# A change to a kernel

A Trainium2 kernel in raw Bass. Each change is traced through the code before it is run; then its result is given, and at the end why.

## The inputs

From the reference program:

~~~python
D_MODEL = 1024
BATCH = 1
SEQ = 256
DEPTH = 1
D_MIX = 2 * D_MODEL
ML_HEADS = 4
ML_DV = D_MODEL // ML_HEADS
ML_DQK = ML_DV // 2
ML_QK = ML_HEADS * ML_DQK
ML_WIDTH = ML_HEADS * ML_DV
SSM_WIDTH = D_MIX - ML_WIDTH
SSM_HEADDIM = 64
SSM_HEADS = SSM_WIDTH // SSM_HEADDIM
SSM_GROUPS = 4
SSM_STATE = 128
SSM_CONV_DIM = SSM_WIDTH + 2 * SSM_GROUPS * SSM_STATE
CONV_K = 5
CHUNK = 128
N_EXPERTS = 64
TOP_K = 8
N_EXPERT_GROUPS = 8
TOPK_GROUPS = 4
D_EXPERT = D_MODEL // 4
ROUTED_SCALE = 2.5
MOE_BLOCK = 512
LN_EPS = 1e-5
RMS_EPS = 1e-5
ALPHA = (2 * DEPTH) ** 0.25
BETA = (8 * DEPTH) ** -0.25
IN_SIZES = (ML_QK, ML_QK, ML_WIDTH, ML_WIDTH, 2 * ML_HEADS, 2 * ML_HEADS, SSM_WIDTH, SSM_CONV_DIM, 2 * SSM_HEADS)
IN_SCALES = (D_MODEL ** -0.5,) * 8 + (0.1 * D_MODEL ** -0.5,)
IN_SPLITS = tuple(int(s) for s in np.cumsum(IN_SIZES)[:-1])
D_IN_PROJ = sum(IN_SIZES)
kernel_name = 'hymba_mlstm_mamba2_moe_encoder_block'
~~~

The reference program's inputs, by name, type and shape:

~~~text
x: float32 [1, 256, 1024]
w_in: float32 [1, 1024, 6192]
ml_i_bias: float32 [1, 8]
ml_f_bias: float32 [1, 8]
ml_norm_w: float32 [1, 1024]
conv_w: float32 [1, 5, 2048]
conv_b: float32 [1, 2048]
dt_bias: float32 [1, 32]
a_log: float32 [1, 32]
d_skip: float32 [1, 16]
ssm_norm_w: float32 [1, 1024]
w_out: float32 [1, 2048, 1024]
ln1_g: float32 [1, 1024]
ln1_b: float32 [1, 1024]
w_router: float32 [1, 1024, 64]
router_bias: float32 [1, 64]
w_exp_gate: float32 [1, 64, 1024, 256]
w_exp_up: float32 [1, 64, 1024, 256]
w_exp_down: float32 [1, 64, 256, 1024]
w_sh_gate: float32 [1, 1024, 256]
w_sh_up: float32 [1, 1024, 256]
w_sh_down: float32 [1, 256, 1024]
ln2_g: float32 [1, 1024]
ln2_b: float32 [1, 1024]
~~~

## The kernel

This version passes the check below. Parts that the changes do not touch are left out, as marked.

~~~python
from contextlib import ExitStack
import concourse.bass as bass
from concourse import mybir
F32 = mybir.dt.float32
F32R = mybir.dt.float32r
BF16 = mybir.dt.bfloat16
I32 = mybir.dt.int32
ALU = mybir.AluOpType
ACT = mybir.ActivationFunctionType
AX_X = mybir.AxisListType.X
P = 128
D = 1024
S = 256
T = S // P
KD = D // P
H = 4
DV = D // H
# ... lines 18 to 25 left out
E = 64
# ... lines 27 to 33 left out
R = P // 2
# ... lines 35 to 95 left out
def build(nc, a, out):
    ctx = ExitStack()
    with ctx:
        def sem(name):
            return ctx.enter_context(nc.semaphore(name))
# ... lines 101 to 118 left out
        bank = [ctx.enter_context(nc.psum_tensor(f"bank{i}", [P, 512], F32)) for i in range(8)]
# ... lines 120 to 220 left out
        stat = small("stat", [P, 8, 6])
        mv = small("mv", [P, 8, 2])
        vv = small("vv", [P, 5, 16])
# ... lines 224 to 227 left out
        before = small("before", [P, P], BF16)
# ... lines 229 to 244 left out
        s_out = sem("s_out")
# ... lines 246 to 292 left out
        var_ready = sem("var_ready")
        sqrt_done = sem("sqrt_done")
        y_ready = sem("y_ready")
        h_ready = sem("h_ready")
        logit_ready = sem("logit_ready")
        score_ready = sem("score_ready")
        gates_done = sem("gates_done")
        h_part0 = sem("h_part0")
        rest_ready = sem("rest_ready")
        eid_ready = sem("eid_ready")
        need_ready = sem("need_ready")
        chosen_ready = sem("chosen_ready")
        h_rest0 = sem("h_rest0")
        h_part1 = sem("h_part1")
        h_part2 = sem("h_part2")
        sh_gu = sem("sh_gu")
        sel_bf = sem("sel_bf")
        rank_ready = sem("rank_ready")
        gate_parts = sem("gate_parts")
        s_pool = sem("s_pool")
        onehot_ready = sem("onehot_ready")
        gather_ready = sem("gather_ready")
        gathered = sem("gathered")
        slotT_ready = sem("slotT_ready")
        slotT_read = sem("slotT_read")
        gu_ready = sem("gu_ready")
        silu_done = sem("silu_done")
        hidden_ready = sem("hidden_ready")
        hidT_ready = sem("hidT_ready")
        hidT_read = sem("hidT_read")
        down_ready = sem("down_ready")
        down_piece = sem("down_piece")
        yhi_piece = sem("yhi_piece")
        ylo_piece = sem("ylo_piece")
        moe_first = sem("moe_first")
        yhi_ready = sem("yhi_ready")
        ylo_ready = sem("ylo_ready")
# ... lines 330 to 336 stand in the diff
        CPAIR, VSTEP, OSTEP, ZSTEP = 1, 13, 17, 21
        ZROWS = ((ZSTEP, ZSTEP + 1), (ZSTEP + 2,), (ZSTEP + 3,), ())
        ZUNIT = ZSTEP - CPAIR
        M_COL, M_COL2, M_ST, M_CB, M_XS, M_Y, M_SQ, M_H = 0, 1, 2, 6, 10, 14, 18, 20
        MIXED = ((SPLIT_K // 2 + 1, SPLIT_K // 2 + 1), (SPLIT_K // 2 + 2, SPLIT_K // 2 + 3))
        assert MIXED[1][1] == OUNITS
        SRC = {(d, t): [b for b, (bd, _, bt, _) in enumerate(BLOCKS) if (bd, bt) == (d, t)]
               for d in range(2) for t in range(T)}
        FIRST_B = STATIC_B + PER * LOOP0 + EXTRA // 2 + T
        TURN_B = 2 * PER
        assert FIRST_B % 2 == 1
        C0 = 4 * LOOP0
        narrow = [(4 * r, 4) for r in range(LOOP0)]
        wide = [[(NARROW + 4 * r + 2 * i, 2) for i in range(2)] for r in range(LOOP0)]
        static = [(2 * b, 2) for b in range(STATIC_B)]
        BATCHES = [*static[0:2], narrow[0], *static[2:4]]
        for r in range(1, LOOP0):
            BATCHES += [narrow[r], *wide[r - 1]]
        BATCHES += wide[LOOP0 - 1]
        BATCHES[SHARED_B:SHARED_B] = [(None, 1)] * T
        TURN = []
        for r in range(2):
            TURN += [(NARROW + C0 + EXTRA + 4 * r + 2 * i, 2) for i in range(2)] + [(C0 + 4 * r, 4)]
        assert len(BATCHES) == FIRST_B and len(TURN) == TURN_B
        def static_at(b, turn):
            return turn is None and b in STATIC_AT
        def shared(b, turn):
            return b - SHARED_B if turn is None and SHARED_B <= b < SHARED_B + T else None
        def routed(b, turn):
            if turn is not None:
                return turn * TURN_B + (FIRST_B - T + b)
            return b - min(max(b - SHARED_B, 0), T)
        def column(b, turn):
            if turn is None and b < FIRST_B:
                return BATCHES[b][0]
            if turn is None:
# ... lines 373 to 394 left out
        def take(turn, b, whole):
            nonlocal c
            for i, third in enumerate(whole):
# ... lines 398 to 438 left out
        ln2 = place[LN2_AT].rearrange("p (i n) -> p i n", i=2)
        ytmp = place[RESULT].rearrange("p (t n) -> p t n", t=T)
# ... lines 441 to 443 left out
        def _(sp):
            for i in range(FIRST):
                k = slice(i * KD // FIRST, (i + 1) * KD // FIRST)
# ... lines 447 to 478 left out
            def load_batch(b, turn):
# ... lines 480 to 500 left out
                for part in (1, 2):
                    for half in range(2):
                        c = slice(half * D, (half + 1) * D)
# ... lines 504 to 511 left out
                for piece in range(2):
                    c = slice(piece * 256, (piece + 1) * 256)
                    for q in range(w):
# ... lines 515 to 517 left out
                        sp.dma_start(dst, src).then_inc(last_piece if piece == 0 else full[i], 16)
# ... lines 519 to 524 left out
            load_first(14)
            sp.wait_ge(ssm_ready, 4)
            load_first(13)
            sp.wait_ge(decay_exp, FAMS * NB)
            load_first(15)
            sp.wait_ge(y_ready, 1)
            load_first(16)
            load_first(19)
            for u in range(4):
                sp.wait_ge(mix_used, u + 1)
                load_first(u)
            load_first(12)
            sp.wait_ge(y_ssm, G)
            load_first(17)
            sp.wait_ge(mix_used, 5)
            load_first(4)
            sp.wait_ge(mix_used, OUNITS)
            for u in range(5, RING_U):
                load_first(u)
            sp.wait_ge(h_ready, 2 * T)
            load_first(10)
            sp.wait_ge(logit_ready, T)
            load_first(9)
            sp.wait_ge(misc_ready, M_H + 4)
            sp.wait_ge(h_part2, 2 * T)
            load_first(11)
            load_first(18)
            sp.wait_ge(eid_ready, 1)
            load_batch(BETWEEN, None)
            for c in range(PLACES, PARTS * STATIC):
                load_first(c)
            for b in range(STATIC_AT[-1] + 1, FIRST_B):
                load_batch(b, None)
            n_turns = sp.value_load(rounds[0:1, 0:1], min_val=1, max_val=6)
            with sp.Fori(0, n_turns) as j:
                for b in range(TURN_B):
# ... lines 561 to 571 stand in the diff
            nc.gpsimd.memset(xpad[:, :, 0:2], 0.0).then_inc(pads_ready, 1)
            nc.gpsimd.memset(xpad[:, :, S + 2:S + 4], 0.0).then_inc(pads_ready, 1)
            nc.gpsimd.memset(onesb[:], 1.0).then_inc(pads_ready, 1)
            pool.wait_ge(proj_ready, 2)
            pool.dma_start(identb[:], a["ident"]).then_inc(s_mask, 16)
            pool.dma_start(negm[:], a["negm"]).then_inc(s_mask, 16)
            pool.dma_start(chan[:], a["chan"]).then_inc(s_vec, 16)
            pool.dma_start(rbias[:], a["rbias"].to_broadcast([P, E])).then_inc(s_vec, 16)
            pool.dma_start(nrm, a["nrm"].to_broadcast([P, D])).then_inc(s_vec, 16)
            pool.dma_start(before[:], a["before"]).then_inc(s_vec, 16)
            pool.wait_ge(row_ready, 1)
            pool.dma_start(rows_hbm.rearrange("o d r t -> (o d r) t"), row_t).then_inc(rows_out, 16)
            pool.wait_ge(rows_out, 16)
            pool.wait_ge(s_mask, 32)
            def decay_rows(fam):
                i = ROWS_AT[fam]
                r0 = ML0 if fam == 0 else 4 * (fam - 1)
                pool.dma_start(rows[i], rows_hbm[:, :, r0:r0 + 4, :].to_broadcast([P, 2, 4, S])
                               ).then_inc(rows_full[i], 16)
                pool.wait_ge(rows_full[i], 16 * ROWS_AT[:fam + 1].count(i))
                for d, t in ((0, 0), (0, 1), (1, 0), (1, 1)):
                    c = rows[i][:, d, :, t * P:(t + 1) * P]
                    nc.gpsimd.tensor_tensor(c if d == t else masked[i][:, d, :, :], c,
                                            negm[:, d:d + 1, :].to_broadcast([P, 4, P]),
                                            ALU.add).then_inc(rows_masked, 1)
            decay_rows(0)
            pool.wait_ge(decay_exp, NB)
            nc.gpsimd.memset(ones, 1.0).then_inc(consts_ready, 1)
            decay_rows(1)
            pool.wait_ge(misc_ready, M_XS + 4)
            decay_rows(2)
            pool.wait_ge(weight_ready, NB)
            pool.dma_start(at(O_ST, T * D), a["x"]).then_inc(s_late, 16)
            for fam in range(3, FAMS):
                pool.wait_ge(decay_exp, (fam - 1) * NB)
                decay_rows(fam)
# ... lines 608 to 611 left out
            for g in range(G):
                pool.wait_ge(sq_done, g + 1)
                nc.gpsimd.tensor_tensor(zT[:, 2 * g, :], zT[:, 2 * g, :], zT[:, 2 * g + 1, :], ALU.add
                                        ).then_inc(sq_sum, 1)
            pool.wait_ge(misc_ready, M_SQ + 2)
            pool.dma_start(wr, a["wr"]).then_inc(s_wr, 16)
            nc.gpsimd.iota(iota, [[1, M]], base=1, channel_multiplier=0,
                           allow_small_or_imprecise_dtypes=True).then_inc(consts_ready, 1)
            halves = [slice(0, 512), slice(512, D)]
            for half in range(2):
                c = halves[half]
                pool.wait_ge(h_part0, 1 + half)
                nc.gpsimd.tensor_tensor(h_rest[:, c], h[:, 0, c], h_part[0][:, 0, c], ALU.subtract).then_inc(h_rest0, 1)
            for half in range(2):
                c = halves[half]
                pool.wait_ge(h_part1, 1 + half)
                nc.gpsimd.tensor_tensor(h_part[2][:, 0, c], h_rest[:, c], h_part[1][:, 0, c], ALU.subtract
                                        ).then_inc(h_part2, 1)
            pool.wait_ge(var_ready, 3)
            pool.dma_start(pk, a["pk"]).then_inc(s_pk, 16)
            pool_chain = [0]
            def pool_link(ins):
                ins.then_inc(s_pool, 1)
                pool_chain[0] += 1
                pool.wait_ge(s_pool, pool_chain[0])
            def gate_split(parts, rest, src):
                pool_link(nc.gpsimd.tensor_copy(parts[:, :, :, 0], src))
                pool_link(nc.gpsimd.tensor_tensor(rest, src, parts[:, :, :, 0], ALU.subtract))
                pool_link(nc.gpsimd.tensor_copy(parts[:, :, :, 1], rest))
                nc.gpsimd.tensor_tensor(parts[:, :, :, 2], rest, parts[:, :, :, 1], ALU.subtract
                                        ).then_inc(gate_parts, 1)
            pool.wait_ge(need_ready, 1)
            for t in range(T):
                nc.gpsimd.tensor_scalar(gate[:, t, :], gate[:, t, :], need[:, 1, t:t + 1], ROUTED_SCALE / ALPHA, ALU.mult,
                                        ALU.mult).then_inc(gates_done, 1)
            pool.wait_ge(gates_done, T)
# ... lines 648 to 653 stand in the diff
                if n == 2:
                    pe.wait_ge(gate_read, 1)
                elif n > 2:
                    pe.wait_ge(proj_evac, n - 2)
            def misc(m):
                if m >= 2:
                    pe.wait_ge(misc_evac, m - 1)
                return bank[4 + m % 2]
            def project_unit(n):
                bank_free(n)
                u = n - 1
                if u == 0:
                    pe.wait_ge(s_first, 16)
                else:
                    pe.wait_ge(unit_full[u % RING_U], 16 * (u // RING_U + 1))
                w = unit[u % RING_U]
                for j in range(2):
                    if u == 0 and j == 1:
                        pe.wait_ge(unit_full[0], 16)
                    for k in range(KD):
                        if u < CUNITS or u >= ZUNIT:
                            wk = w[:, (j * KD + k) * P:(j * KD + k + 1) * P]
                            xk = xT[:, k, :]
                        else:
                            wk = xT[:, k, j * P:(j + 1) * P]
                            xk = w[:, k * S:(k + 1) * S]
                        mm = nc.tensor.matmul(bank[n % 2][:, j * S:(j + 1) * S], wk, xk,
                                              start=(k == 0), stop=(k == KD - 1))
                        if j == 1 and k == KD - 1:
                            mm.then_inc(proj_ready, 1)
            for k in range(KD):
                if k % (KD // FIRST) == 0:
                    pe.wait_ge(s_gatew[k // (KD // FIRST)], 32)
                mm = nc.tensor.matmul(bank[0][:, 0:S], wgi[:, k, :], xT[:, k, :],
                                      start=(k == 0), stop=(k == KD - 1))
            mm.then_inc(proj_ready, 1)
            for n in range(CPAIR, CPAIR + 4):
                project_unit(n)
            for n in range(CPAIR + 4, CPAIR + 8):
                project_unit(n)
                if n == CPAIR + 4:
# ... lines 695 to 697 left out
                    for i, src in enumerate((g_tr, g_sp)):
# ... lines 699 to 703 left out
                    for i, src in enumerate((col_d, col_o)):
# ... lines 705 to 735 left out
            for t in range(T):
                for hd in range(H):
# ... lines 738 to 744 left out
                    for d in range(2):
# ... lines 746 to 749 left out
                        for j, b in enumerate(SRC[d, t]):
# ... lines 751 to 755 left out
            for g in range(G):
# ... lines 757 to 767 left out
                for c in range(2):
                    ps = bank[6 + g % 2][:, c * S:(c + 1) * S]
                    for d, s, first, last in ((0, 0, True, False), (0, 1, False, False),
                                              (1, 0, False, False), (1, 1, False, True)):
                        for i in range(2):
                            j = 2 * c + i
                            rows_i = slice(i * HP, (i + 1) * HP)
# ... lines 775 to 860 left out
            for half in range(2):
                c = slice(half * 512, (half + 1) * 512)
# ... lines 863 to 866 left out
            for half in range(2):
                c = slice(half * 512, (half + 1) * 512)
# ... lines 869 to 951 left out
            def batch(b, turn, v):
# ... lines 953 to 961 left out
                rows = [slice(q * m, (q + 1) * m) for q in range(w)]
# ... lines 963 to 981 left out
                for k in range(KD):
# ... lines 983 to 1000 left out
                    if k == 4 and t_all is None:
# ... lines 1002 to 1010 left out
                        cols = slice(c, c + w) if turn is None else bass.ds(c, w)
# ... lines 1012 to 1057 left out
                            c = half * D + f * 512
                            mm = nc.tensor.matmul(bank[4 + 2 * t_all + half][:, :], phhT[:, f, :],
                                                  place[at_q[2][0]][:, c:c + 512], start=False, stop=False,
                                                  skip_group_check=True)
                    if t_all != 0:
                        mm.then_inc(free[at_q[2][0]], 1)
                    return
                down(bank[2], 0, 512).then_inc(down_ready, 1)
                if first:
                    pe.wait_ge(tokT_read, 2)
                if not closes(b, turn):
                    down(bank[3], D, 512, last=True)
                if closes(b, turn):
                    pe.wait_ge(last_piece, (turn + 1) * (16 * LAST))
                    down(bank[0], D, 256).then_inc(down_piece, 1)
                if flushes(b, turn):
                    pe.wait_ge(ylo_ready, n * 2 + 1)
                    for t in range(T):
                        scatter(t, v, (0,)).then_inc(moe_first, 1)
                if closes(b, turn):
                    for q in range(w):
                        pe.wait_ge(signal(b, turn, 2, q), landed(b, turn, 2, q))
                    down(bank[3], D + 256, 256, last=True)
                    pe.wait_ge(ylo_piece, turn + 1)
            for b in range(FIRST_B):
                batch(b, None, b % 2)
            n_turns = pe.value_load(rounds[0:1, 0:1], min_val=1, max_val=6)
            with pe.Fori(0, n_turns) as j:
                for b in range(TURN_B):
                    batch(b, j, (FIRST_B + b) % 2)
            for piece in range(2):
                if piece:
                    pe.wait_ge(ylo_ready, n_turns * (2 * TURN_B) + 2 * (FIRST_B - T))
                c = slice(piece * 256, (piece + 1) * 256)
                for t in range(T):
                    nc.tensor.matmul(bank[5 + 2 * t][:, c], onehotT[0][:, t, :], y_hi[:, 512:][:, c],
# ... lines 1094 to 1101 stand in the diff
                k = slice(i * KD // FIRST, (i + 1) * KD // FIRST)
                act.dma_start(xT[:, k], a["xT"][:, k]).then_inc(s_gatew[i], 16)
            act.dma_start(rc[:], a["rc"]).then_inc(s_rc, 16)
            act.wait_ge(s_rc, 16)
            act.wait_ge(gates_z, 1)
            nc.scalar.activation(g_u, g_nz, ACT.Exp).then_inc(gates_u, 1)
            nc.scalar.activation(ea[:], rc[:, 2:3], ACT.Exp).then_inc(gates_u, 1)
            def evac(n, dst, src, scale=1.0, func=ACT.Copy):
                act.wait_ge(proj_ready, n + 1)
                nc.scalar.activation(dst, src, func, scale=scale).then_inc(proj_evac, 1)
            def pair(n):
                return bank[n % 2][:, :].rearrange("p (j t) -> p j t", j=2)
            evac(1, qT[:, 0:2, :], pair(1))
            evac(2, qT[:, 2:4, :], pair(2))
            evac(3, kT[:, 0:2, :], pair(3), scale=DQK ** -0.5)
            evac(4, kT[:, 2:4, :], pair(4), scale=DQK ** -0.5)
            def decay_exps(fam, first=0, end=NB):
                for b, (d, s, t, diag) in list(enumerate(BLOCKS))[first:end]:
                    n = fam * NB + b
                    act.wait_ge(rows_masked, 4 * fam + MASKED_AT[b])
                    if n == 0:
                        act.wait_ge(misc_evac, M_COL2 + 1)
                    if n >= 2:
                        act.wait_ge(weight_ready, n - 1)
                    for j in range(4):
                        ps = bank[2 + n % 2][:, j * P:(j + 1) * P]
                        hd = SH + j if fam == 0 else 4 * (fam - 1) + j
                        row = rows[ROWS_AT[fam]][:, d, j, t * P:(t + 1) * P]
                        if diag and d != t:
                            row = masked[ROWS_AT[fam]][:, d, j, :]
                        ex = nc.scalar.activation(ps, row, ACT.Exp,
                                                  bias=colT[:, (0 if diag else 4) + 2 * s + d, hd:hd + 1])
                    ex.then_inc(decay_exp, 1)
            act.wait_ge(em_arg, 1)
            nc.scalar.activation(g_tr, g_m, ACT.Exp).then_inc(em_ready, 1)
            act.wait_ge(pads_ready, 4)
# ... lines 1138 to 1161 left out
            act.wait_ge(var_ready, 1)
            nc.scalar.activation(vv[:, 1, 0:8], vv[:, 0, 0:8], ACT.Sqrt).then_inc(sqrt_done, 1)
            z_copy(1)
            act.wait_ge(norm_ready, 1)
            for i in range(8):
                v = hml[:, i // H, (i % H) * DV:(i % H + 1) * DV]
                nc.scalar.activation(v, v, ACT.Identity, bias=vv[:, 2, i:i + 1], scale=vv[:, 3, i:i + 1]
# ... lines 1169 to 1184 left out
            def h_copy(t):
                for half in range(2):
                    m = M_H + 2 * t + half
                    act.wait_ge(misc_ready, m + 1)
                    nc.scalar.activation(hT[:, 4 * half:4 * half + 4, t * P:(t + 1) * P],
                                         bank[4 + m % 2][:, :].rearrange("p (k t) -> p k t", k=4), ACT.Copy
                                         ).then_inc(misc_evac, 1)
            def roots(c, count):
                act.wait_ge(var_ready, count)
                nc.scalar.activation(vv[:, 1, c], vv[:, 0, c], ACT.Sqrt)
                nc.scalar.activation(vv[:, 2, c], vv[:, 0, c], ACT.Copy, scale=-0.5).then_inc(sqrt_done, 1)
# ... lines 1196 to 1199 left out
            H1 = [slice(0, 512), slice(512, D)]
            def first_part_of(t, c, count):
                act.wait_ge(h_ready, count)
                nc.scalar.activation(h_part[0][:, t, c], h[:, t, c], ACT.Copy).then_inc(h_part0, 1)
            def second_part_of(t, c, count):
                act.wait_ge(h_rest0, count)
                nc.scalar.activation(h_part[1][:, t, c], h_rest[:, c], ACT.Copy).then_inc(h_part1, 1)
            roots(slice(0, 1), 2)
# ... lines 1208 to 1212 left out
            roots(slice(1, 2), 3)
# ... lines 1214 to 1218 left out
            for i in range(2):
                for half in range(2):
                    act.wait_ge(rest_ready, 2 * i + half + 1)
                    nc.scalar.activation(h_part[1 + i][:, 1, H1[half]], bank[half][:, :], ACT.Copy
                                         ).then_inc(h_part2 if i else h_part1, 1)
            def gather_copy(n, v, half):
                act.wait_ge(gather_ready, n)
                nc.scalar.activation(hc[v][:, 4 * half:4 * half + 4, :],
                                     bank[1 + half][:, :].rearrange("p (k c) -> p k c", k=4), ACT.Copy
# ... lines 1228 to 1231 left out
            nc.scalar.activation(rkT[0:E, :], bank[3][0:E, 0:S], ACT.Copy).then_inc(tokT_read, 1)
            act.wait_ge(tokT_ready, 2)
            nc.scalar.activation(gateT, bank[3][0:E, S:2 * S], ACT.Copy).then_inc(tokT_read, 1)
            def expert_batch(b, turn, v):
                p = b if turn is None else turn * TURN_B + (FIRST_B + b)
                q = width(b, turn) - 1
                n = routed(b, turn)
                first = turn is None and b == 0
                if not first:
                    gather_copy(p * 2 + 3, 1 - v, 0)
                    gather_copy(p * 2 + 4, 1 - v, 1)
                if shared(b, turn) == 0:
                    act.wait_ge(sh_gu, 1)
                else:
                    act.wait_ge(free[home(b, turn, 1, q)], uses(b, turn, 1, q) + 1)
                if not first:
                    act.wait_ge(hidden_ready, p)
                nc.scalar.activation(psg, bank[0][:, 0:FE], ACT.Silu).then_inc(silu_done, 1)
                if first:
                    gather_copy(3, 1, 0)
                    gather_copy(4, 1, 1)
                    act.wait_ge(rank_table, 2)
                    nc.scalar.activation(gateJ, bank[5][:, 0:T * NJ].rearrange("p (t q) -> p t q", t=T), ACT.Copy
                                         ).then_inc(gate_table, 1)
                if shared(b, turn) is not None:
                    return
                act.wait_ge(down_ready, n + 1)
                nc.scalar.activation(y_hi[:, 0:512], bank[2][:, :], ACT.Copy).then_inc(yhi_ready, 1)
                if closes(b, turn):
                    act.wait_ge(down_piece, turn + 1)
                    nc.scalar.activation(y_hi[:, 512:768], bank[0][:, 0:256], ACT.Copy).then_inc(yhi_piece, 1)
                act.wait_ge(free[home(b, turn, 2, q)], uses(b, turn, 2, q) + 1)
                if closes(b, turn):
                    nc.scalar.activation(y_hi[:, 768:D], bank[3][:, 0:256], ACT.Copy).then_inc(yhi_ready, 1)
                else:
                    nc.scalar.activation(y_hi[:, 512:D], bank[3][:, :], ACT.Copy).then_inc(yhi_ready, 1)
            for b in range(FIRST_B):
                expert_batch(b, None, b % 2)
            n_turns = act.value_load(rounds[0:1, 0:1], min_val=1, max_val=6)
            with act.Fori(0, n_turns) as j:
# ... lines 1272 to 1277 stand in the diff
            chain = [0]
            def link(ins):
                ins.then_inc(s_dve, 1)
                chain[0] += 1
                dve.wait_ge(s_dve, chain[0])
            dve.wait_ge(proj_ready, 1)
            dve.wait_ge(s_rc, 16)
            link(V.tensor_scalar(g_z, bank[0][0:R, 0:S], rc[:, 0:1], rc[:, 1:2], ALU.add, ALU.mult))
            V.tensor_copy(g_it, bank[0][R:2 * R, 0:S]).then_inc(gate_read, 1)
            V.scalar_tensor_tensor(out=g_nz, in0=g_z, scalar=-1.0, in1=g_z, op0=ALU.mult,
                                   op1=ALU.min).then_inc(gates_z, 1)
            link(V.memset(g_zero, 0.0))
            dve.wait_ge(gates_u, 2)
            link(V.tensor_scalar(g_w, g_u, 2.0, None, ALU.add))
            link(V.reciprocal(g_r, g_w))
            link(V.tensor_tensor(g_s, g_u, g_r, ALU.mult))
            link(V.tensor_tensor(g_s2, g_s, g_s, ALU.mult))
            link(V.tensor_scalar(g_p, g_s2, 1.0 / 17.0, None, ALU.mult))
            for k in range(15, 2, -2):
                link(V.scalar_tensor_tensor(out=g_p, in0=g_p, scalar=1.0 / k, in1=g_s2, op0=ALU.add, op1=ALU.mult))
            link(V.scalar_tensor_tensor(out=g_p, in0=g_p, scalar=1.0, in1=g_s, op0=ALU.add, op1=ALU.mult))
            link(V.tensor_scalar(g_w, g_z, 0.0, None, ALU.max))
            link(V.scalar_tensor_tensor(out=g_sp, in0=g_p, scalar=2.0, in1=g_w, op0=ALU.mult, op1=ALU.add))
            link(V.tensor_scalar(mcol[:], ea[:], -1.0, None, ALU.mult))
            link(V.tensor_scalar(g_dec, g_sp, mcol[:], None, ALU.mult))
            link(V.tensor_tensor_scan(g_cum[:, 0:P], g_dec[:, 0:P], g_zero[:, 0:P], 0.0, ALU.add, ALU.add))
            link(V.tensor_tensor(inic[:], g_cum[:, P - 1:P], rc[:, 5:6], ALU.mult))
            link(V.tensor_tensor_scan(g_cum[:, P:S], g_dec[:, P:S], g_zero[:, P:S], inic[:], ALU.add, ALU.add))
            link(V.tensor_scalar(g_x, g_cum, rc[:, 3:4], None, ALU.mult))
            link(V.scalar_tensor_tensor(out=g_x, in0=g_dec, scalar=rc[:, 4:5], in1=g_x, op0=ALU.mult, op1=ALU.add))
            link(V.tensor_tensor(g0m[:], g_cum[:, P - 1:P], rc[:, 6:7], ALU.mult))
            link(V.scalar_tensor_tensor(out=col_d, in0=g_it, scalar=rc[:, 7:8], in1=g_x, op0=ALU.add,
                                        op1=ALU.subtract))
            link(V.tensor_scalar(col_o, col_d, g0m[:], None, ALU.add))
            link(V.tensor_tensor_scan(g_m[0:RD, :], col_d[0:RD, :], col_d[0:RD, :], NEG, ALU.max, ALU.max))
# ... lines 1313 to 1318 left out
            V.tensor_tensor(g_m, row_t, g_x, ALU.subtract).then_inc(em_arg, 1)
# ... lines 1320 to 1327 left out
            def conv(c):
                link(V.tensor_scalar(xbc[:, c, :], xpad[:, c, 0:S], convw[:, c, 0:1], convb[:, c:c + 1],
                                     ALU.mult, ALU.add))
                for k in range(1, TAPS):
                    ins = V.scalar_tensor_tensor(out=xbc[:, c, :], in0=xpad[:, c, k:k + S],
                                                 scalar=convw[:, c, k:k + 1], in1=xbc[:, c, :],
                                                 op0=ALU.mult, op1=ALU.add)
                    if k < TAPS - 1:
                        link(ins)
                ins.then_inc(conv_done, 1)
            def weights(fam, between=()):
# ... lines 1339 to 1342 left out
                for b, (d, s, t, _) in enumerate(BLOCKS):
# ... lines 1344 to 1386 left out
            for t in range(T):
                for hd in range(H):
                    for d in range(2):
# ... lines 1390 to 1395 left out
                        link(V.reciprocal(dcol[:, 1:2], dcol[:, 0:1]))
                        if d == 0:
                            ins = V.tensor_scalar(dst, ps[:, 0:DV], dcol[:, 1:2], None, ALU.mult)
                        else:
                            ins = V.scalar_tensor_tensor(out=dst, in0=ps[:, 0:DV], scalar=dcol[:, 1:2], in1=dst,
                                                         op0=ALU.mult, op1=ALU.add)
                        ins.then_inc(ml_read, 1)
# ... lines 1403 to 1406 left out
            def rsqrt(c, count):
                dve.wait_ge(sqrt_done, count)
                link(V.reciprocal(vv[:, 3, c], vv[:, 1, c]))
                link(V.tensor_tensor(vv[:, 4, c], vv[:, 3, c], vv[:, 3, c], ALU.mult))
                link(V.tensor_tensor(vv[:, 4, c], vv[:, 4, c], vv[:, 0, c], ALU.mult))
                link(V.tensor_scalar(vv[:, 4, c], vv[:, 4, c], -0.5, 1.5, ALU.mult, ALU.add))
                link(V.tensor_tensor(vv[:, 3, c], vv[:, 3, c], vv[:, 4, c], ALU.mult))
            def ssm_out(g):
                dve.wait_ge(ssm_ready, g + 1)
                for c in range(2 * g, 2 * g + 2):
                    v = xbc[:, KD + c, :]
                    ins = V.scalar_tensor_tensor(out=v, in0=v, scalar=chan[:, c:c + 1],
                                                 in1=bank[6 + g % 2][:, c % 2 * S:(c % 2 + 1) * S],
                                                 op0=ALU.mult, op1=ALU.add)
                ins.then_inc(ssm_read, 1)
# ... lines 1422 to 1431 left out
            for i in range(8):
                ins = V.bn_stats(stat[:, i, :], hml[:, i // H, (i % H) * DV:(i % H + 1) * DV])
            link(ins)
            for i in range(8):
                ins = V.bn_aggr(mv[:, i, :], stat[:, i, :])
            link(ins)
            V.tensor_scalar(vv[:, 0, 0:8], mv[:, :, 1], EPS, None, ALU.add).then_inc(var_ready, 1)
            dve.wait_ge(var_ready, 1)
            rsqrt(slice(0, 8), 1)
            V.scalar_tensor_tensor(out=vv[:, 2, 0:8], in0=mv[:, :, 0], scalar=-1.0, in1=vv[:, 3, 0:8],
# ... lines 1442 to 1462 left out
            for m in range(2):
                fix = zT[:, 4 * m:4 * m + 2, :].rearrange("p c t -> p (c t)")
                dve.wait_ge(ss_root, m + 1)
                link(V.reciprocal(inv_s[m], inv_s[m]))
# ... lines 1467 to 1470 left out
                for g in range(2 * m, 2 * m + 2):
                    for c in range(2 * g, 2 * g + 2):
                        v = xbc[:, KD + c, :]
                        ins = V.scalar_tensor_tensor(out=v, in0=v, scalar=chan[:, KD + c:KD + c + 1],
                                                     in1=inv_s[m][:, g % 2 * S:(g % 2 + 1) * S],
                                                     op0=ALU.mult, op1=ALU.mult)
                    ins.then_inc(y_ssm, 1)
            def rsqrt_of(t, count):
                dve.wait_ge(sqrt_done, count)
                r, n, root = vv[:, 3, t:t + 1], vv[:, 4, t:t + 1], vv[:, 1, t:t + 1]
                link(V.reciprocal(r, root))
                link(V.scalar_tensor_tensor(out=n, in0=r, scalar=vv[:, 2, t:t + 1], in1=r, op0=ALU.mult, op1=ALU.mult))
                link(V.scalar_tensor_tensor(out=r, in0=n, scalar=1.5, in1=r, op0=ALU.add, op1=ALU.mult))
            def layer_norm():
                for t in range(T):
                    for half in range(2):
                        dve.wait_ge(mix_used, MIXED[t][half])
                        c = slice(half * 512, (half + 1) * 512)
                        link(V.scalar_tensor_tensor(out=h[:, t, c], in0=xin[:, t, c], scalar=ALPHA,
                                                    in1=bank[2 * t + half][:, :], op0=ALU.mult, op1=ALU.add))
                        link(V.bn_stats(stat[:, 2 * t + half, :], h[:, t, c]))
                    link(V.bn_aggr(mv[:, t, :], stat[:, 2 * t:2 * t + 2, :].rearrange("p a b -> p (a b)")))
                    V.tensor_scalar(vv[:, 0, t:t + 1], mv[:, t, 1:2], EPS, None, ALU.add).then_inc(var_ready, 1)
                    dve.wait_ge(var_ready, 2 + t)
                    link(V.scalar_tensor_tensor(out=h[:, t, :], in0=h[:, t, :], scalar=mv[:, t, 0:1], in1=ln1[:, 0, :],
                                                op0=ALU.subtract, op1=ALU.mult))
                    rsqrt_of(t, 2 + t)
                    for half in range(2):
                        c = slice(half * 512, (half + 1) * 512)
                        V.scalar_tensor_tensor(out=h[:, t, c], in0=h[:, t, c], scalar=vv[:, 3, t:t + 1],
# ... lines 1501 to 1503 left out
            def top_k(t):
                dve.wait_ge(score_ready, t + 1)
                link(V.tensor_tensor(choice, score[:, t, :], rbias[:], ALU.add))
                for g in range(EG):
                    ins = V.max(top8[:, g, :], choice[:, g * 8:(g + 1) * 8])
                link(ins)
# ... lines 1510 to 1527 left out
            for t in range(T):
                ins = V.scalar_tensor_tensor(out=rk[:, t, :], in0=bank[3][:, 128 + t * E:128 + (t + 1) * E],
                                             scalar=1.0, in1=selb[:, t, :], op0=ALU.add, op1=ALU.mult)
            ins.then_inc(rk_ready, 1)
# ... lines 1532 to 1539 left out
            one_hot(0, 0, 2, rk, slice(0, 2))
# ... lines 1541 to 1554 left out
            V.reciprocal(need[:, 1, :], need[:, 0, :]).then_inc(need_ready, 1)
            V.tensor_scalar(n_narrow, every, wide, None, ALU.subtract)
# ... lines 1557 to 1562 left out
            V.tensor_scalar(pre_narrow, pre[:, 1:2], pre[:, 0:1], None, ALU.subtract)
# ... lines 1564 to 1569 left out
            link(V.tensor_scalar(past, pre[:, 2:3], held, float(NARROW), ALU.subtract, ALU.add))
# ... lines 1571 to 1580 left out
            one_hot(1, 1, 2, rk, slice(2, 4))
            dve.wait_ge(rank_table, 1)
            V.tensor_copy(eid[0:1, :], bank[4][0:1, T * NJ:(T + 1) * NJ]).then_inc(eid_ready, 1)
            V.tensor_copy(rkJ, bank[4][:, 0:T * NJ].rearrange("p (t q) -> p t q", t=T)).then_inc(table_ready, 1)
            dve.wait_ge(table_ready, 1)
            def expert_batch(b, turn, v):
                p = b if turn is None else turn * TURN_B + (FIRST_B + b)
                n = routed(b, turn)
                w = width(b, turn)
                m = P // w
                is_routed = shared(b, turn) is None
                if is_routed:
                    dve.wait_ge(slotT_ready, n + 1)
                    for q in range(w):
                        V.tensor_reduce(gcol[q * m:(q + 1) * m, :], bank[1][q * m:(q + 1) * m, S + 3 * q:S + 3 * q + 3],
                                        AX_X, ALU.add)
                    V.tensor_copy(onehotT[v][:], bank[1][:, 0:S].rearrange("p (t s) -> p t s", t=T)
                                  ).then_inc(slotT_read, 1)
                after = b + 2
                if shared(after, turn) is None:
                    w2 = width(after, turn)
                    c = column(after, turn)
                    table = rk if static_at(after, turn) else rkJ
                    one_hot(p + 2, v, w2, table, slice(c, c + w2) if turn is None else bass.ds(c, w2))
                dve.wait_ge(silu_done, p + 1)
                if is_routed:
                    dve.wait_ge(slotT_read, n + 1)
                V.scalar_tensor_tensor(out=phh, in0=psg, scalar=gcol if is_routed else 1.0 / ALPHA, in1=bank[0][:, FE:2 * FE],
                                       op0=ALU.mult, op1=ALU.mult).then_inc(hidden_ready, 1)
                dve.wait_ge(hidT_ready, p + 1)
                V.tensor_copy(phhT, bank[1][:, 0:2 * P].rearrange("p (f s) -> p f s", f=2)).then_inc(hidT_read, 1)
                if not is_routed:
                    return
                def rest_of_y(c, ps):
                    return V.tensor_tensor(y_lo[:, c], ps, y_hi[:, c].bitcast(F32), ALU.subtract)
                dve.wait_ge(yhi_ready, n * 2 + 1)
                rest_of_y(slice(0, 512), bank[2][:, :]).then_inc(ylo_ready, 1)
# ... lines 1618 to 1624 stand in the diff
                if closes(b, turn):
                    rest_of_y(slice(768, D), bank[3][:, 0:256]).then_inc(ylo_ready, 1)
                else:
                    rest_of_y(slice(512, D), bank[3][:, :]).then_inc(ylo_ready, 1)
            for b in range(FIRST_B):
                expert_batch(b, None, b % 2)
            n_turns = dve.value_load(rounds[0:1, 0:1], min_val=1, max_val=6)
# ... lines 1632 to 1662 stand in the diff
    import numpy as np
    f = np.float32
    v = {k: np.asarray(x) for k, x in v.items()}
    x = v["x"][0]
    w = v["w_in"][0]
    q0, k0, v0, o0, i0, f0, z0, c0, d0 = 0, 512, 1024, 2048, 3072, 3080, 3088, 4112, 6160
    rows = lambda m: m.reshape(-1, P, m.shape[1]).transpose(1, 0, 2)
    out = {}
    out["x"] = rows(x).reshape(P, T * D)
    out["xT"] = rows(x.T)
    wgi = np.zeros((D, 2, R), f)
    rc = np.zeros((R, RC), f)
    rc[:, 2] = NEG
    for d in range(2):
        m = slice(RD * d + ML0, RD * d + ML0 + H)
        s = slice(RD * d, RD * d + SH)
        wgi[:, 0, m] = w[:, f0 + d * H:f0 + (d + 1) * H]
        wgi[:, 1, m] = w[:, i0 + d * H:i0 + (d + 1) * H]
        wgi[:, 0, s] = w[:, d0 + d * SH:d0 + (d + 1) * SH]
        rc[m, 0] = v["ml_f_bias"][0, d * H:(d + 1) * H]
        rc[s, 0] = v["dt_bias"][0, d * SH:(d + 1) * SH]
        rc[m, 1], rc[s, 1] = -1, 1
        rc[m, 2] = 0
        rc[s, 2] = v["a_log"][0, d * SH:(d + 1) * SH]
        rc[m, 5] = rc[s, 6] = 1
        rc[m, 7] = v["ml_i_bias"][0, d * H:(d + 1) * H]
        for q in (m, s):
            rc[q, 3] = 1 - 2 * d
            rc[q, 4] = d
    out["wgi"] = wgi.reshape(KD, P, 2 * R).transpose(1, 0, 2)
    out["rc"] = rc
    xbc_order = np.concatenate([np.arange(D, CH), np.arange(D)])
    chans = np.concatenate([np.arange(q0, v0), c0 + xbc_order, np.arange(z0, c0)])
    wc = w[:, chans].reshape(KD, P, CUNITS + KD // 2, 2, P)
    out["wc"] = wc.transpose(2, 1, 3, 0, 4).reshape(CUNITS + KD // 2, P, UNIT)
    wn = np.concatenate([w[:, v0:o0], w[:, o0:i0]], 1).reshape(KD, P, KD, S)
# ... lines 1699 to 1744 left out
~~~

## The check

Each version is built for the chip and then run in the instruction-level simulator with its race detector on. The run must end, and the outputs must be finite and agree with the reference within bounds. A version can fail by a data race, a semaphore race, a deadlock, NaN or inf, wrong values, a read of memory that it has not written, or a refusal by the build. The simulator fills memory that was never written with NaN and refuses most reads of bytes that still belong to an earlier tile.

## Change 1, to the kernel above

~~~diff
--- before.py
+++ after.py
@@ -330,7 +330,7 @@
         moe_ready = sem("moe_ready")
         out_ready = [sem(f"out_ready{t}") for t in range(T)]
         s_dve = sem("s_dve")
-        STORES = ((slice(0, D),), (slice(0, 512), slice(512, D)))
+        scaled = sem("scaled")
         ML_BANK = [bank[i] for i in (6, 7, 4, 5)]
         GU = slice(0, KD * 512)
         DOWN = slice(KD * 512, KD * 512 + 2 * D)
@@ -561,11 +561,12 @@
                     load_batch(b, j)
             sp.wait_ge(free[LN2_AT], n_turns * turn_fills[LN2_AT] + before_turns[0][LN2_AT])
             sp.dma_start(place[LN2_AT], a["ln"][:, 2 * D:4 * D].to_broadcast([P, 2 * D])).then_inc(s_ln2, 16)
-            for t in range(T):
-                for i, c in enumerate(STORES[t]):
-                    sp.wait_ge(out_ready[t], i + 1)
+            for half in range(2):
+                c = slice(half * 512, (half + 1) * 512)
+                for t in range(T):
+                    sp.wait_ge(out_ready[t], half + 1)
                     sp.dma_start(out[0, t * P:(t + 1) * P, c], ytmp[:, t, c]).then_inc(s_out, 16)
-            sp.wait_ge(s_out, 16 * sum(len(c) for c in STORES))
+            sp.wait_ge(s_out, 16 * 2 * T)
         @block.gpsimd
         def _(pool):
             nc.gpsimd.memset(vext[:, :, :, DV:DV + 1], 1.0).then_inc(pads_ready, 1)
@@ -648,6 +649,10 @@
             gate_split(first_part, first_rest, gate[:, :, 0:STATIC])
             pool.wait_ge(gate_table, 1)
             gate_split(job_part, gateJ, gateJ)
+            for half in range(2):
+                c = slice(half * 512, (half + 1) * 512)
+                pool.wait_ge(scaled, half + 1)
+                nc.gpsimd.tensor_tensor(ytmp[:, 0, c], ytmp[:, 0, c], ln2[:, 1, c], ALU.add).then_inc(out_ready[0], 1)
         @block.tensor
         def _(pe):
             def bank_free(n):
@@ -1094,8 +1099,7 @@
                                      start=False, stop=False, skip_group_check=True)
                     mm = nc.tensor.matmul(bank[5 + 2 * t][:, c], onehotT[0][:, t, :], y_lo[:, 512:][:, c],
                                           start=False, stop=True, skip_group_check=True)
-                    if piece:
-                        mm.then_inc(moe_ready, 1)
+                    mm.then_inc(moe_ready, 1)
         @block.scalar
         def _(act):
             for i in range(FIRST):
@@ -1272,6 +1276,10 @@
                 for b in range(TURN_B):
                     expert_batch(b, j, (FIRST_B + b) % 2)
             roots(slice(0, T), 4)
+            for half in range(2):
+                c = slice(half * 512, (half + 1) * 512)
+                act.wait_ge(var_ready, 5 + half)
+                nc.scalar.activation(ytmp[:, 0, c], ytmp[:, 0, c], ACT.Copy, scale=vv[:, 3, 0:1]).then_inc(scaled, 1)
         @block.vector
         def _(dve):
             V = nc.vector
@@ -1618,7 +1626,7 @@
                 if closes(b, turn):
                     for t in range(T):
                         dve.wait_ge(moe_first, turn * T + (T + t + 1))
-                        V.bn_stats(stat[:, 2 * t, :], bank[4 + 2 * t][:, :])
+                        V.bn_stats(stat[:, 3 * t, :], bank[4 + 2 * t][:, :])
                     dve.wait_ge(yhi_piece, turn + 1)
                     rest_of_y(slice(512, 768), bank[0][:, 0:256]).then_inc(ylo_piece, 1)
                 dve.wait_ge(yhi_ready, n * 2 + 2)
@@ -1632,31 +1640,36 @@
             with dve.Fori(0, n_turns) as j:
                 for b in range(TURN_B):
                     expert_batch(b, j, (FIRST_B + b) % 2)
-            for t in range(T):
-                dve.wait_ge(moe_ready, t + 1)
-                ins = V.bn_stats(stat[:, 2 * t + 1, :], bank[5 + 2 * t][:, :])
+            for piece in range(2):
+                for t in range(T):
+                    dve.wait_ge(moe_ready, piece * T + t + 1)
+                    ins = V.bn_stats(stat[:, 3 * t + 1 + piece, :], bank[5 + 2 * t][:, piece * 256:(piece + 1) * 256])
             link(ins)
             for t in range(T):
-                ins = V.bn_aggr(mv[:, t, :], stat[:, 2 * t:2 * t + 2, :].rearrange("p a b -> p (a b)"))
+                ins = V.bn_aggr(mv[:, t, :], stat[:, 3 * t:3 * t + 3, :].rearrange("p a b -> p (a b)"))
             link(ins)
             V.tensor_scalar(vv[:, 0, 0:T], mv[:, 0:T, 1], EPS / ALPHA ** 2, None, ALU.add).then_inc(var_ready, 1)
             dve.wait_ge(var_ready, 4)
-            def centre(t):
-                for half in range(2):
-                    c = slice(half * 512, (half + 1) * 512)
-                    ins = V.scalar_tensor_tensor(out=ytmp[:, t, c], in0=bank[4 + 2 * t + half][:, :],
-                                                 scalar=mv[:, t, 0:1], in1=ln2[:, 0, c], op0=ALU.subtract,
-                                                 op1=ALU.mult)
-                return ins
+            def centre(t, half):
+                c = slice(half * 512, (half + 1) * 512)
+                return V.scalar_tensor_tensor(out=ytmp[:, t, c], in0=bank[4 + 2 * t + half][:, :], scalar=mv[:, t, 0:1],
+                                              in1=ln2[:, 0, c], op0=ALU.subtract, op1=ALU.mult)
             dve.wait_ge(s_ln2, 16)
-            link(centre(0))
-            rsqrt(slice(0, T), 4)
-            for t in range(T):
-                if t == 1:
-                    link(centre(1))
-                for c in STORES[t]:
-                    V.scalar_tensor_tensor(out=ytmp[:, t, c], in0=ytmp[:, t, c], scalar=vv[:, 3, t:t + 1],
-                                           in1=ln2[:, 1, c], op0=ALU.mult, op1=ALU.add).then_inc(out_ready[t], 1)
+            link(centre(0, 0))
+            dve.wait_ge(sqrt_done, 4)
+            r, n = vv[:, 3, 0:T], vv[:, 4, 0:T]
+            link(V.reciprocal(r, vv[:, 1, 0:T]))
+            link(V.tensor_tensor(n, r, r, ALU.mult))
+            link(V.tensor_tensor(n, n, vv[:, 2, 0:T], ALU.mult))
+            V.scalar_tensor_tensor(out=r, in0=n, scalar=1.5, in1=r, op0=ALU.add, op1=ALU.mult).then_inc(var_ready, 1)
+            centre(0, 1).then_inc(var_ready, 1)
+            dve.wait_ge(var_ready, 6)
+            centre(1, 0)
+            link(centre(1, 1))
+            for half in range(2):
+                c = slice(half * 512, (half + 1) * 512)
+                V.scalar_tensor_tensor(out=ytmp[:, 1, c], in0=ytmp[:, 1, c], scalar=vv[:, 3, 1:2], in1=ln2[:, 1, c],
+                                       op0=ALU.mult, op1=ALU.add).then_inc(out_ready[1], 1)
 NAMES = ["wgi", "xT", "wc", "wn", "wo", "ws", "we", "before", "rc", "ident", "negm", "convw", "convb", "chan", "rbias",
          "nrm", "ln", "x", "wr", "pk"]
 def layout(**v):
~~~

### Trace

**Step 1. Hunks in order.**
- Semaphores: the tuple `STORES` goes and `scaled` comes.
- SP tail: four stores of `[P, 512]`, with half outer and t inner, waiting on `out_ready[t]` at `half + 1`. The end wait is `16 * 2 * T` on `s_out`.
- Pool tail: two adds of `ln2[:, 1, c]` into `ytmp[:, 0, c]`, wait on `scaled`, increment `out_ready[0]`.
- PE tail: `moe_ready` is incremented for both pieces, on banks 5 and 7.
- ACT tail: two scaled copies of `ytmp[:, 0, c]`, wait on `var_ready` 5 and 6, increment `scaled`.
- DVE in `expert_batch`: the statistics slot `2 * t` becomes `3 * t`.
- DVE tail: `bn_stats` by halves of banks 5 and 7, aggregation over three slots, per-half `centre`, a new Newton sequence, and direct output only for t = 1.

**Step 2. Stores.** Does every wait have its increment? T = 2. The order is (half 0, t 0), (half 0, t 1), (half 1, t 0), (half 1, t 1). `out_ready[0]` gets 1 and 2 from Pool alone, and `out_ready[1]` gets 1 and 2 from DVE alone. `s_out` reaches 64, and the wait is 16·2·2 = 64. `STORES` has no printed use left after the hunks. Each semaphore keeps one incrementing engine, so no wait can be met by a foreign increment.

**Step 3. Pool's adds.** Who wrote the bytes? `ytmp[:, 0, c]` comes from ACT, and the wait `pool.wait_ge(scaled, half + 1)` covers it. `ln2[:, 1, c]` comes from the SP DMA that increments `s_ln2`. Pool does not wait on that itself. DVE does, with `dve.wait_ge(s_ln2, 16)` before `centre(0, 0)`. DVE then raises `var_ready` to 5, ACT waits for 5, and ACT raises `scaled`. The chain reaches Pool. Both operands are in SBUF, so the rule that GpSimd cannot touch PSUM is kept. Output and first input are the same elements, each core on its own partitions.

**Step 4. ACT's copies.** `roots(slice(0, T), 4)` waits `var_ready` ≥ 4, computes `vv[:, 1]` and then `vv[:, 2]` = −0.5·var, and raises `sqrt_done` to 4. Earlier values are 1 from the eight-wide root, then 2 and 3. For half 0, ACT waits for `var_ready` 5, which sits on the final write of `r = vv[:, 3, 0:T]`. `centre(0, 0)` was linked before that. For half 1, ACT waits for 6, which sits on `centre(0, 1)`. A `[P, 1]` scale operand is what ScalarE takes, as `vv[:, 3, i:i + 1]` already shows with Identity. Here the function is Copy. The Trainium skill, in "ScalarE activation tables", says Copy has its own operand handling but forbids no pointer scale. A refusal here is only a small residual risk.

**Step 5. `var_ready` and the Newton step.** Do the counts fit? 1 comes from the eight-wide part, 2 and 3 from `layer_norm`, 4 after the aggregation, 5 after r and 6 after the second centre. All come from DVE, whose queue is FIFO. r = 1/root, n = r·r, n = n·(−0.5·var), r = (n + 1.5)·r. The algebra is the same as in `rsqrt_of`. Each dependent pair is separated by `link`. DVE waits for 6 before using r as the scalar for t = 1, and `link(centre(1, 1))` covers both centres of t = 1. No gap there, and no cycle: DVE waits on ACT only through `sqrt_done`, and ACT needs only 4 for that.

**Step 6. Statistics slots.** For t = 0 the slots are 0, 1, 2, and for t = 1 they are 3, 4, 5. `stat` has 8. In the closing batch `stat[:, 0]` and `stat[:, 3]` are written, each from 512 columns. The tail writes 1, 4, 2, 5 in that order. The slice `3 * t:3 * t + 3` reads 18 values, all written. The counts are 512, 256, 256. Whether `bn_aggr` weights by the stored counts is something the Trainium skill does not say, so this remains a minor doubt about values.

**Step 7. PE tail counts.** Increments come as (piece 0, t 0) = 1, (piece 0, t 1) = 2, (piece 1, t 0) = 3, (piece 1, t 1) = 4. DVE waits `piece * T + t + 1` = 1, 2, 3, 4. The numbers match, and the matmuls carry `start=False`, so no written-bits are cleared between the pieces.

**Step 8. What does PE do while DVE reads piece 0?** DVE at value 1 runs `V.bn_stats(stat[:, 1, :], bank[5][:, 0:256])`, and at 2 the same on `bank[7][:, 0:256]`. PE, after piece 0, meets only this:
`pe.wait_ge(ylo_ready, n_turns * (2 * TURN_B) + 2 * (FIRST_B - T))`
and then writes `bank[5][:, 256:512]` and `bank[7][:, 256:512]`. Does that wait place PE after DVE's reads? The last `ylo_ready` increment is on `rest_of_y(slice(768, D), bank[3][:, 0:256])`, inside the final `expert_batch`. The `bn_stats` of banks 5 and 7 come after it in DVE's program. So the wait orders PE after the subtraction and not after the statistics.

In the other direction, DVE's wait for 1 places its read after PE's piece-0 matmuls of bank 5 only. The piece-1 matmuls of bank 5 raise 3, which DVE awaits only for its third read. So the read of bank 5 columns 0:256 and the write of bank 5 columns 256:512 have no edge either way. They also start from the same event: the last `ylo_ready` frees both engines, with `moe_ready` normally already at 2. Bank 7 has the same pair at value 2.

**Step 9. Do disjoint columns save it?** Both accesses cover all 128 partitions of one 2 KiB bank. The Trainium skill's page "PSUM — Partial Sum Buffer" says that a TensorE write and a VectorE read in the same bank and quadrant at once raise `PSUM_COLLISION`, disjoint columns included, and that guarding must be by bank × quadrant rather than by address. Before the change, `if piece:` held the increment back until both halves were written, so DVE read bank 5 only after PE had left it. That guard is what the hunk removed. The printed closing batch also places its columns 512:768 in `bank[0]` and 768:D in `bank[3]`, so a reader of one never meets a writer in the same bank there.

**Step 10. Remaining reads.** `centre` reads banks 4 to 7 after `moe_ready` 4, when PE has finished. `centre(0, 1)` on DVE and ACT's half 0 copy touch different columns of SBUF `ytmp`, with no bank rule involved. Pool and DVE write different t. These close.

**Step 11. Weighing.** Steps 2 to 5, 7 and 10 close. Step 4 leaves the operand form of Copy, and step 6 leaves the unequal counts. Step 8 is an unordered pair on every schedule: a PE write and a DVE read in bank 5, and again in bank 7, released by one common increment. The forecast is that the race check reports a PSUM bank conflict between the piece-1 matmul and the piece-0 `bn_stats` before any value comparison.

Verdict before the run: it fails with a data race (chance of passing: 7 in 100).

### Result

The version failed with a data race.

~~~text
PsumBankConflict: PSUM bank conflict (core 0): PE WRITE(bank5) and the earlier DVE READ(bank5) both use PSUM bank 5, partitions 0-31, and nothing orders them: the earlier instruction is DVE instruction #613 and engine PE is only synchronized with DVE instructions through #612.
Prior Instruction I-7439 : DVE BNStats wait:S[moe_ready]>=1 out=[dt.float32@stat_set+6:[[48, 128], [1, 6]]] in=[dt.float32@bank5_set:[[512, 128], [1, 256]]] 
Current Instruction I-5449 :  PE Matmult wait:S[ylo_ready]>=R[PE_tmp_5446] out=[dt.float32@bank5_set+256:[[512, 128], [1, 256]]] in=[dt.float32r@y_hi_54_set+768:[[1024, 128], [1, 256]], dt.float32r@onehotT0_56_set:[[256, 128], [1, 128]]] start_tensor_calc=False stop_tensor_calc=False tile_size=(128, 128) tile_position=(0, 0) 
~~~

## Trying a fix

Step 8 found it: DVE #613, I-7439, is the piece-0 `bn_stats` on `bank5`; PE's I-5449 is the piece-1 write, ordered only through #612. Bank 7 repeats it. PE must wait for each read; DVE's `var_ready` can signal that, adding no semaphore.

~~~diff
--- before.py
+++ after.py
@@ -1096,4 +1096,6 @@
                 c = slice(piece * 256, (piece + 1) * 256)
                 for t in range(T):
+                    if piece:
+                        pe.wait_ge(var_ready, 4 + t)
                     nc.tensor.matmul(bank[5 + 2 * t][:, c], onehotT[0][:, t, :], y_hi[:, 512:][:, c],
                                      start=False, stop=False, skip_group_check=True)
@@ -1276,8 +1278,8 @@
                 for b in range(TURN_B):
                     expert_batch(b, j, (FIRST_B + b) % 2)
-            roots(slice(0, T), 4)
+            roots(slice(0, T), 6)
             for half in range(2):
                 c = slice(half * 512, (half + 1) * 512)
-                act.wait_ge(var_ready, 5 + half)
+                act.wait_ge(var_ready, 7 + half)
                 nc.scalar.activation(ytmp[:, 0, c], ytmp[:, 0, c], ACT.Copy, scale=vv[:, 3, 0:1]).then_inc(scaled, 1)
         @block.vector
@@ -1645,4 +1647,6 @@
                     dve.wait_ge(moe_ready, piece * T + t + 1)
                     ins = V.bn_stats(stat[:, 3 * t + 1 + piece, :], bank[5 + 2 * t][:, piece * 256:(piece + 1) * 256])
+                    if piece == 0:
+                        ins.then_inc(var_ready, 1)
             link(ins)
             for t in range(T):
@@ -1650,5 +1654,5 @@
             link(ins)
             V.tensor_scalar(vv[:, 0, 0:T], mv[:, 0:T, 1], EPS / ALPHA ** 2, None, ALU.add).then_inc(var_ready, 1)
-            dve.wait_ge(var_ready, 4)
+            dve.wait_ge(var_ready, 6)
             def centre(t, half):
                 c = slice(half * 512, (half + 1) * 512)
@@ -1664,5 +1668,5 @@
             V.scalar_tensor_tensor(out=r, in0=n, scalar=1.5, in1=r, op0=ALU.add, op1=ALU.mult).then_inc(var_ready, 1)
             centre(0, 1).then_inc(var_ready, 1)
-            dve.wait_ge(var_ready, 6)
+            dve.wait_ge(var_ready, 8)
             centre(1, 0)
             link(centre(1, 1))
~~~

`var_ready` stands at 3 before the tail; the two piece-0 reads make 4 and 5, and PE awaits each before writing that bank. Aggregation then makes 6, the Newton result 7, `centre(0, 1)` 8, and all printed later waits shift by two. DVE's first reads need only piece 0, so no cycle arises. An unprinted use of `var_ready` would upset the count; unequal counts in `bn_aggr` and Copy's pointer scale are smaller risks. Chance of passing: 85 in 100.

The patched version passed the check.

The run confirms that the race on bank 5 is gone and that no later fault shows in the check; the patched version was not run on a chip. The patch cures the fault in both banks, though the failing message named only bank 5. It gives up the overlap of a piece-1 write with the piece-0 read of the same bank. A bank 5 write may still overlap the bank 7 read.

## Why change 1 failed

The deciding rule is in the PSUM page of the Trainium skill and in the message: a TensorE write and a VectorE read need an order per bank and 32-partition quadrant, whatever the columns. Before the change `if piece:` protected these lines, since DVE's wait on `moe_ready` for each bank was met only after both pieces of that bank.

By that page the fault shows on a chip when the accesses overlap: `PSUM_COLLISION` is raised and colliding reads mostly return wrong data.

The trace in hindsight. The forecast was right. Step 8 decided it, and step 9 supplied the bank rule.

One detail is false in step 8, "the last `ylo_ready` frees both engines", repeated in step 11 as "released by one common increment". Of the two, only PE waits there on `ylo_ready`. The DVE read waits for `moe_ready` ≥ 1 and merely follows the incrementing `rest_of_y` in its queue. The missing edge is unaffected.

Step 10 is also false where it says that Pool and DVE write different t. `centre(0, 0)` and `centre(0, 1)` on DVE write t = 0 of `ytmp`, as Pool's adds do. The two writes of each half are ordered through `var_ready` and `scaled`, so no race follows.

Step 9's remark that a reader "never meets a writer in the same bank there" rests partly on left-out lines of `batch`.

The patched version keeps ACT's Copy with a `[P, 1]` scale and the aggregation of 512, 256 and 256 columns, so the doubts of steps 4 and 6 are settled for this check.

To carry over. When a semaphore increment is moved earlier so that a VectorE or ScalarE read of one part of a PSUM bank can start sooner, check that TensorE's next write to any column of that bank in the same 32-partition quadrants is ordered after this read, not only after an earlier instruction of the reading engine.
